# A change to a kernel

A Trainium2 kernel in raw Bass. Each change is traced through the code before it is run; then its result is given, and at the end why.

## The inputs

From the reference program:

~~~python
D_MODEL = 1024
BATCH = 1
SEQ = 256
DEPTH = 1
HEAD_DIM = 64
Q_BLOCK = 128
EPS = 1e-6
NEG = -1e30
FORCE_SCORE = 1e4
SB_HEADS = 8
SB_W = SB_HEADS * HEAD_DIM
NSA_HEADS = 8
NSA_GROUPS = 2
NSA_HPG = NSA_HEADS // NSA_GROUPS
NSA_W = NSA_HEADS * HEAD_DIM
NSA_KV_W = NSA_GROUPS * HEAD_DIM
CMP_LEN = 32
CMP_STRIDE = 16
SEL_BLOCK = 64
SEL_TOPN = 4
WINDOW = 256
HGRN_HEADS = 4
HGRN_DK = 128
HGRN_DV = 128
HGRN_K_W = HGRN_HEADS * HGRN_DK
HGRN_V_W = HGRN_HEADS * HGRN_DV
HGRN_CHUNK = 64
N_BRANCH = 3
IN_SPLITS = (SB_W, SB_W, SB_W, NSA_W, 6 * NSA_KV_W, 3 * NSA_HEADS, HGRN_K_W, HGRN_K_W, HGRN_V_W, HGRN_V_W, N_BRANCH * D_MODEL)
IN_WIDTH = sum(IN_SPLITS)
PEER_HEADS = 8
PEER_NKEYS = 128
PEER_EXPERTS = PEER_NKEYS * PEER_NKEYS
PEER_TOPK = 16
PEER_QDIM = 128
PEER_TOK_CHUNK = 128
DEPTH_2 = 2
N_A_LAYERS = DEPTH_2 // 2
N_B_LAYERS = DEPTH_2 - N_A_LAYERS
D_FF = 256 * ((8 * D_MODEL // 3 + 255) // 256)
CONV_WIDTH = 3
N_HEADS = D_MODEL // (2 * HEAD_DIM)
def setup_inputs(seed=0):
    out = dict(first_inputs(seed))
    for name, value in second_inputs(seed + 1).items():
        if name != "x":
            out[name + "_2"] = value
    return out
def setup_inputs(seed=0):
    import zlib
    import numpy as np
    out = dict(_drawn_inputs(seed))
    spreads = {}
    factors = {'norm_mix': 3.025,
     'norm_ffn': 15.169,
     'hgrn_norm': 6.316,
     'g_kv_2': 3.285,
     'g_subln_2': 50.901,
     'nsa_cmp_pe': 5.588}
    for name, (base, spread) in spreads.items():
        noise = np.random.default_rng([zlib.crc32(name.encode()), seed]).standard_normal(out[name].shape)
        drawn = base * np.exp(spread * noise) if base else spread * noise
        out[name] = jnp.asarray(drawn.astype(out[name].dtype))
    for name, factor in factors.items():
        out[name] = (out[name] * factor).astype(out[name].dtype)
    return out
~~~

## The kernel

This version passes the check below. Parts that the changes do not touch are left out, as marked.

~~~python
from contextlib import ExitStack
import concourse.bass as bass
import concourse.mybir as mybir
import numpy as np
F32, F32R = mybir.dt.float32, mybir.dt.float32r
U32 = mybir.dt.uint32
ALU = mybir.AluOpType
ACT = mybir.ActivationFunctionType
AX = mybir.AxisListType
P = 128
T, D = 256, 1024
TT = T // P
# ... lines 13 to 26 left out
LEVELS = 8
F_FF = 2816
FF_STEPS = F_FF // 256
CONV_W = 3
PANEL = 2048
PC = 256
SLOTS = 3
PE_HEADS, PE_K, PE_KEYS = 8, 16, 128
GROUP = 4
GROUPS = PE_K // GROUP
ROW = 2 * D
DIAGS = 8
LAMBDA_INIT = 0.8 - 0.6 * float(np.exp(-0.3))
DIFF_HEADS = 8
C_SBQ, C_SBK, C_SBV, C_NQ, C_CMP, C_SEL, C_WIN, C_NG = 0, 512, 1024, 1536, 2048, 2304, 2560, 2816
C_HQ, C_HF, C_HI, C_HG, C_MERGE = 2840, 3352, 3864, 4376, 4888
N_GATES = 24
def plan_panels():
    plan = []
    def add(name, count, pieces=1, words=PANEL, banks=(0, 1)):
        for j in range(count):
            b = banks[j % len(banks)] if banks else None
            plan.append((name, pieces, words, b))
    add("sb", 6)
    add("nsa_q", 2, pieces=4)
    add("nsa_kv", 3)
    add("nsa_gate", 1, words=KD * N_GATES, banks=(1,))
    add("hg", 8, banks=(1,))
    for _ in range(3):
        add("merge", 4, banks=(1, 0))
        add("branch", 2, pieces=2, banks=())
    add("w_out", 4)
    add("peer_q", 4)
    def ffn(name):
        for i in range(FF_STEPS):
            add(name, 2)
            if i:
                add(name, 1, banks=())
        add(name, 1, banks=())
    ffn("ffn0")
    add("conv_in", 12, banks=(0, 1, 2))
    add("conv_out", 4, banks=())
    ffn("ffn1")
    add("kv", 8)
    ffn("ffn2")
    add("q", 4)
    add("o", 4, banks=())
    ffn("ffn3")
    return plan
PLAN = plan_panels()
NP = len(PLAN)
FIRST = {}
for _p, _e in enumerate(PLAN):
    FIRST.setdefault(_e[0], _p)
BANK = [e[3] for e in PLAN]
WORDS = [e[2] for e in PLAN]
LANDED = [16 * sum(PLAN[q][1] for q in range(p % SLOTS, p + 1, SLOTS)) for p in range(NP)]
EVAC = [sum(b is not None for b in BANK[:p]) for p in range(NP + 1)]
XPOSE = [("mix", 4), ("hg", 2), ("peer", 4), ("f0", 4), ("conv", 4), ("f1", 4), ("kv", 4), ("attn", 4), ("diff", 4), ("f3", 4)]
XBASE = {n: sum(b for _, b in XPOSE[:k]) for k, (n, _) in enumerate(XPOSE)}
XEND = {n: XBASE[n] + b for n, b in XPOSE}
XIDX = {n: k for k, (n, _) in enumerate(XPOSE)}
_splits = [(n, 2 * b) for n, b in XPOSE]
_splits.insert(XIDX["kv"] + 1, ("f2", KD))
SBASE = {n: sum(b for _, b in _splits[:k]) for k, (n, _) in enumerate(_splits)}
SEND = {n: SBASE[n] + b for n, b in _splits}
GAIN = {n: KD * j for n, j in (("f0", 0), ("conv", 2), ("f1", 4), ("f2", 6), ("attn", 8), ("f3", 10))}
CMP_AT = KD * 12
GAIN.update(mix=P, peer=P + KD, kv=P + 2 * KD)
TAPS = P + 3 * KD
GAIN["diff"] = TAPS + CONV_W * KD
KEYS_AT = GAIN["diff"] + 1
assert CMP_AT + CMP_LEN == P
NORMS = [("mix", 2, 1 / D, 1.0), ("hg", 8, 1 / 128, 1.0), ("peer", 2, 1 / D, 1.0), ("final", 2, 1 / D, 1.0),
         ("f0", 2, 1 / D, 1.0), ("p0", 2, 1 / D, 0.5), ("conv", 2, 1 / D, 1.0), ("pc", 2, 1 / D, 1.0),
         ("f1", 2, 1 / D, 1.0), ("p1", 2, 1 / D, 0.5), ("kv", 2, 1 / D, 1.0),
         ("p2", 2, 1 / D, 0.5), ("attn", 2, 1 / D, 1.0), ("diff", 16, 1 / 128, 1.0 - LAMBDA_INIT),
         ("pa", 2, 1 / D, 1.0), ("f3", 2, 1 / D, 1.0), ("p3", 2, 1 / D, 0.5)]
NIDX = {n: k for k, (n, *_) in enumerate(NORMS)}
HEAD_NORMS = ("hg", "diff")
# ... lines 107 to 112 stand in the diff
MERGE_STEP = 6
PT_AT = T + TT * (T // CMP_STRIDE)
SMALL_LOADS = 8
def build(nc, io):
    ctx = ExitStack()
    with ctx:
        place = {}
        def sb(name, shape, dt=F32):
            place[name] = -(-nc.sbuf_base // 32) * 32
            return ctx.enter_context(nc.sbuf_tensor(name, shape, dt))
        def over(name, shape, at, skip=0):
            return nc.alloc_sbuf_tensor_at(name, shape, F32, offset=place[at] + skip)
        def sem(name):
            return ctx.enter_context(nc.semaphore(name))
        raw = [sb(f"raw{s}", [P, PANEL]) for s in range(SLOTS)]
        hi = [sb(f"hi{s}", [P, PANEL], F32R) for s in range(SLOTS)]
        lo = [sb(f"lo{s}", [P, PANEL], F32R) for s in range(SLOTS)]
        x = sb("x", [P, TT, D])
        xn = sb("xn", [P, TT, D])
        xh = sb("xh", [P, KD, T], F32R)
        xl = sb("xl", [P, KD, T], F32R)
        oh = sb("oh", [P, 3, PAIRS, T], F32R)
        ol = sb("ol", [P, 3, PAIRS, T], F32R)
        ah = sb("ah", [P, 2, T], F32R)
        al = sb("al", [P, 2, T], F32R)
        ident = sb("ident", [P, P])
        cols = sb("cols", [P, KEYS_AT + PE_KEYS])
        rowbuf = sb("rowbuf", [P, 3, P])
        gb = sb("gb", [P, D])
        minus_half = sb("minus_half", [P, 16])
        slopes = sb("slopes", [P, 8])
        ss = sb("ss", [P, len(NORMS), 16])
        rstd = sb("rstd", [P, len(NORMS), 16])
        iota16 = sb("iota16", [P, PE_K])
        ARENA = 16968
        arena = sb("arena", [P, ARENA])
        top = [0]
        def carve(*shape, at=None, dt=None):
            n = int(np.prod(shape))
            a = top[0] if at is None else at
            top[0] = a + n
            assert top[0] <= ARENA, (top[0], ARENA)
            v = arena[:, a:a + n]
            if dt is not None:
                v = v.bitcast(dt)
            if len(shape) == 2:
                v = v.rearrange("p (a b) -> p a b", a=shape[0])
            if len(shape) == 3:
                v = v.rearrange("p (a b c) -> p a b c", a=shape[0], b=shape[1])
            return v
        dist = carve(len(BLOCKS), P)
        strict = carve(P)
        level_mask = carve(LEVELS, P)
        zeros = carve(T)
        dist_c = carve(TT, CPAD)
        valid_c = carve(TT, CPAD)
        wcmp_k, wcmp_v = carve(CMP_LEN // 2, HD), carve(CMP_LEN // 2, HD)
        mixer_base = top[0]
        sb_q, sb_k, sb_v = carve(PAIRS, T), carve(PAIRS, T), carve(TT, SB_W)
        sb_u = [carve(BW) for _ in range(2)]
        sb_p = [carve(BW) for _ in range(2)]
        sb_e = [[carve(P + 1), carve(T + 1)] for _ in range(2)]
        sb_a = [carve(BW) for _ in range(2)]
        sb_pt = [carve(3, P) for _ in range(2)]
        nsa_base = top[0]
        n_q = carve(PAIRS, T)
        n_cmp = carve(2, T)
        gate_rows = carve(T)
        cmp_blk = [carve(2, CMP_LEN // 2, N_CMP) for _ in range(2)]
        vc_rows = carve(N_CMP)
        k_lev = carve(LEVELS, T, at=nsa_base)
        gm_base = top[0]
        top[0] = max(top[0], nsa_base + PAIRS * T + 3 * T + 4 * CMP_LEN // 2 * N_CMP + N_CMP)
        n_ksel, n_kwin, n_vsel, n_vwin = carve(T), carve(T), carve(TT, P), carve(TT, P)
        n_gate = carve(TT, N_GATES)
        kc, vc = carve(CPAD), carve(2, HD)
        gm = [carve(4, T, at=gm_base + 4 * T * half) for half in range(2)]
        hg_g, hg_k = carve(TT, HG_W), carve(HG_HEADS, T)
        top[0] = mixer_base
        n_sc = [carve(BW) for _ in range(4)]
        n_pt = [carve(3, P) for _ in range(4)]
# ... lines 194 to 203 left out
        a_m = [xn[:, t, :].rearrange("p (l t) -> p l t", l=LEVELS) for t in range(TT)]
# ... lines 205 to 208 left out
        home = [carve(ROW) for _ in range(6)]
        rows = [over(f"rows{j}", [P, ROW], "oh", 4 * ROW * j)[:, :] for j in range(3)]
        rows += home[1:] + home[:1]
        rows += [raw[s][:, :] for s in late]
        rows += [over(f"rows_{w}{s}", [P, ROW], f"{w}{s}")[:, :] for w in ("hi", "lo") for s in late]
        rows.append(over("rows_xh", [P, ROW], "xh")[:, :])
        EARLY = 2
        assert len(rows) == PE_K and place["ol"] == place["oh"] + 4 * 3 * PAIRS * T and place["al"] == place["ah"] + 4 * 2 * T
# ... lines 217 to 239 left out
        df_sc = [carve(BW) for _ in range(4)]
        df_pt = [carve(3, P) for _ in range(2)]
# ... lines 242 to 248 left out
        PS = ctx.enter_context(nc.psum_tensor("ps", [P, 4, 512], F32))
        ACC = ctx.enter_context(nc.psum_tensor("acc", [P, 4, 512], F32))
        def bank(b):
            return PS[:, b, :] if b < 4 else ACC[:, b - 4, :]
# ... lines 253 to 266 left out
        rows_ready = [sem(f"rows_ready{t}") for t in range(TT)]
        hg_sq, df_sq = sem("hg_sq"), sem("df_sq")
# ... lines 269 to 273 left out
        gain_used = sem("gain_used")
# ... lines 275 to 322 left out
        def _(sp):
# ... lines 324 to 392 left out
            for j in range(8):
                load(FIRST["kv"] + j, rows_1024(io["w_kv_2"], j * PC))
# ... lines 395 to 405 left out
        def _(pool):
# ... lines 407 to 415 left out
            table(g.memset(ident[:, :], 0.0))
            select(ident[:, :], [[-1, P]], 0, 1, ALU.not_equal, 1.0)
            table(g.memset(minus_half[:, :], -0.5))
            rstd_steps = [0]
            def norm_tile(name, t):
                k = NIDX[name]
                _, w, scale, factor = NORMS[k]
                c = slice(t * w // TT, (t + 1) * w // TT)
                m, rs = ss[:, k, c], rstd[:, k, c]
                pool.wait_ge(*{"hg": (hg_sq, TT * HG_HEADS), "diff": (df_sq, TT * DIFF_HEADS)}.get(name, (sumsq[t], SUMS[name])))
# ... lines 426 to 471 left out
            spread = {"hg": io["hgrn_norm"], "peer": io["norm_ffn"], "final": io["norm_final"].unsqueeze(0),
# ... lines 473 to 475 left out
            gain_free = {"peer": (h_silu, 4), "final": (gain_used, TT), "p0": (x_updated, X_AT["final"])}
            for k, (name, _) in enumerate(POSTS[1:]):
                gain_free[name] = (gain_used, TT * (k + 2))
# ... lines 479 to 482 left out
            load_gain("peer")
            norm("peer")
            def gather(n):
                pool.wait_ge(idx_ready, n + 1)
                for r in range(GROUPS):
# ... lines 488 to 495 left out
                    for k in range(r * GROUP, (r + 1) * GROUP):
                        g.indirect_dma_start(out=rows[k], out_offset=None, in_=io["peer_uv"],
# ... lines 498 to 501 left out
            for t in range(TT):
                norm_tile("final", t)
                norm_tile("f0", t)
# ... lines 505 to 515 left out
            norm("conv")
            post("pc")
            norm("f1")
            post("p1")
            norm("kv")
            post("p2")
            norm("attn")
# ... lines 523 to 532 left out
            norm("diff")
            post("pa")
            norm("f3")
            post("p3")
        @block.scalar
        def _(act):
# ... lines 539 to 547 left out
            small += [(rowbuf[GAIN[n] - P:GAIN[n] - P + KD, 1, :], src.rearrange("(c p) -> c p", p=P))
                      for n, src in (("mix", io["norm_mix"][0]), ("peer", io["norm_ffn"][0]), ("kv", io["g_kv_2"]))]
            small.append((rowbuf[GAIN["diff"] - P:KEYS_AT - P, 1, :], io["g_subln_2"]))
            small.append((rowbuf[TAPS - P:GAIN["diff"] - P, 1, :], io["w_conv_2"][0].rearrange("j (c p) -> (j c) p", p=P)))
# ... lines 552 to 557 left out
            def norm_rows(name):
                k = NIDX[name]
                wait(act, turned, XBASE[name])
                nc.scalar.activation(xn[:, 0, :], x[:, 0, :], ACT.Square, accum_out=ss[:, k, 0:1]).then_inc(sumsq[0], 1)
                act.wait_ge(rstd_ready[1], k + 1)
                nc.scalar.activation(xn[:, 1, :], x[:, 1, :], ACT.Copy, scale=rstd[:, k, 1:2]).then_inc(rows_ready[1], 1)
            def turn(name, out, gain):
                for b in range((SEND[name] - SBASE[name]) // 2):
                    if name in XBASE:
                        act.wait_ge(turned, XBASE[name] + b + 1)
                    src = ACC[:, b, :].rearrange("p (k t) -> p k t", k=2)
                    if gain is None:
                        nc.scalar.activation(out[:, 2 * b:2 * b + 2, :], src, ACT.Copy).then_inc(turned_hi, 2)
                        continue
                    for j in range(2):
                        c = GAIN[gain] + (2 * b + j if gain != "diff" else 0)
                        nc.scalar.activation(out[:, 2 * b + j, :], src[:, j, :], ACT.Copy, scale=cols[:, c:c + 1])\
                            .then_inc(turned_hi, 1)
            act.wait_ge(x_loaded, 16)
            nc.scalar.activation(xn[:, 0, :], x[:, 0, :], ACT.Square, accum_out=ss[:, NIDX["mix"], 0:1]).then_inc(sumsq[0], 1)
# ... lines 578 to 581 left out
            turn("mix", xh, "mix")
# ... lines 583 to 729 left out
            for p in range(m0 + 4, FIRST["w_out"]):
# ... lines 731 to 733 left out
                if p == m0 + 2 * MERGE_STEP - 1:
                    turn("hg", oh[:, 2, :, :], None)
# ... lines 736 to 741 left out
            norm_rows("peer")
            turn("peer", xh, "peer")
# ... lines 744 to 759 left out
            def weights(n):
                for r in range(GROUPS):
# ... lines 762 to 765 left out
                    for k in range(r * GROUP, (r + 1) * GROUP):
                        wait(act, v_used, PE_K * n + k + 1 - DIAGS)
                        nc.scalar.activation(diag[:, k % DIAGS, :], ident[:, :], ACT.Copy, scale=pe_act[:, k:k + 1]).then_inc(diag_ready, 1)
# ... lines 769 to 804 left out
            def post(name, panels):
                k, after = NIDX[name], dict(POSTS)[name]
                for t in range(TT):
                    act.wait_ge(*((branch_half, [n for n, _ in POSTS].index(name) + 1) if t == 0 else (panel_used, panels)))
# ... lines 809 to 818 left out
                nc.scalar.activation(xn[:, 0, :], x[:, 0, :], ACT.Copy, scale=rstd[:, k, 0:1]).then_inc(rows_ready[0], 1)
                turn(after, xh, after)
            split(FIRST["ffn0"] + 1)
            turn("f0", xh, "f0")
# ... lines 823 to 825 left out
            def conv(j):
# ... lines 827 to 833 left out
            peeled(act, 4, conv)
# ... lines 835 to 838 left out
            post("p1", FIRST["kv"])
            for j in range(8):
                p = FIRST["kv"] + j
# ... lines 842 to 848 left out
            turn("f2", xh, "f2")
# ... lines 850 to 868 left out
            def diff_out(h, b):
                act.wait_ge(df_out, h + 1)
                for t in range(TT):
                    wait(act, df_sq, TT * (h - 2) + t + 1)
                    nc.scalar.activation(sq_dump[:, (TT * b + t) * P:(TT * b + t + 1) * P], bank(2 + b)[:, t * P:(t + 1) * P], ACT.Square,
                                         accum_out=ss[:, NIDX["diff"], bass.ds(h + t * DIFF_HEADS, 1)]).then_inc(df_sq, 1)
# ... lines 875 to 887 left out
            turn("diff", xh, "diff")
# ... lines 889 to 894 left out
        def _(dve):
# ... lines 896 to 905 left out
            def square(rows, dump, out):
                return v.scalar_tensor_tensor(out=dump, in0=rows, scalar=1.0, in1=rows, op0=ALU.mult, op1=ALU.mult, accum_out=out)
            def norm_rows(name):
                k = NIDX[name]
                wait(dve, turned, XBASE[name])
                square(x[:, 1, :], xn[:, 1, :], ss[:, k, 1:2]).then_inc(sumsq[1], 1)
                dve.wait_ge(rstd_ready[0], k + 1)
                v.tensor_scalar(xn[:, 0, :], x[:, 0, :], rstd[:, k, 0:1], None, ALU.mult).then_inc(rows_ready[0], 1)
            def turn(name, out_hi, out_lo, gain):
                for b in range((SEND[name] - SBASE[name]) // 2):
                    dve.wait_ge(turned_hi, SBASE[name] + 2 * b + 2)
                    src = ACC[:, b, :].rearrange("p (k t) -> p k t", k=2)
                    for j in range(2):
                        c = GAIN[gain] + (2 * b + j if gain != "diff" else 0) if gain else 0
                        s = cols[:, c:c + 1] if gain else 1.0
                        v.scalar_tensor_tensor(out=out_lo[:, 2 * b + j, :], in0=src[:, j, :], scalar=s,
                                               in1=out_hi[:, 2 * b + j, :].bitcast(F32), op0=ALU.mult, op1=ALU.subtract).then_inc(turned_lo, 1)
            dve.wait_ge(x_loaded, 16)
            k = NIDX["mix"]
            square(x[:, 1, :], xn[:, 1, :], ss[:, k, 1:2]).then_inc(sumsq[1], 1)
            for t in range(TT):
                dve.wait_ge(rstd_ready[t], k + 1)
                v.tensor_scalar(xn[:, t, :], x[:, t, :], rstd[:, k, t:t + 1], None, ALU.mult).then_inc(rows_ready[t], 1)
            split(0)
            dve.wait_ge(cols_ready, 1)
            turn("mix", xh, xl, "mix")
# ... lines 932 to 1105 left out
            for t in range(TT):
                own = slice(t * HG_HEADS, (t + 1) * HG_HEADS)
                dve.wait_ge(rstd_ready[t], k + 1)
                v.tensor_tensor(heads(hg_o)[:, own], heads(hg_o)[:, own], rstd[:, k, own].unsqueeze(2).to_broadcast([P, HG_HEADS, P]), ALU.mult)\
                    .then_inc(rows_ready[t], 1)
# ... lines 1111 to 1138 left out
            for p in range(m0 + 4, FIRST["w_out"]):
# ... lines 1140 to 1146 left out
                if p == m0 + 2 * MERGE_STEP - 1:
                    turn("hg", oh[:, 2, :, :], ol[:, 2, :, :], None)
# ... lines 1149 to 1155 left out
            norm_rows("peer")
            turn("peer", xh, xl, "peer")
            dve.wait_ge(turned, XEND["peer"])
            dve.wait_ge(spread_loaded, 16 * 2)
            for t in range(TT):
                dve.wait_ge(rows_ready[t], XIDX["peer"] + 1)
                v.tensor_tensor(xn[:, t, :], xn[:, t, :], gb[:, :], ALU.mult).then_inc(gain_used, 1)
            dve.wait_ge(gain_used, TT)
# ... lines 1164 to 1238 left out
            def dots(n, t, r):
                for k in range(r * GROUP, (r + 1) * GROUP):
                    dve.wait_ge(row_landed[k], 16 * (n + 1))
                    v.scalar_tensor_tensor(out=rows[k][:, 0:D], in0=rows[k][:, 0:D], scalar=1.0, in1=xn[:, t, :], op0=ALU.mult, op1=ALU.mult,
# ... lines 1243 to 1282 left out
            for t in range(TT):
# ... lines 1284 to 1287 left out
                square(x[:, t, :], xn[:, t, :], ss[:, k, t:t + 1]).then_inc(sumsq[t], 1)
# ... lines 1289 to 1292 left out
                k = NIDX["f0"]
                square(x[:, t, :], xn[:, t, :], ss[:, k, t:t + 1]).then_inc(sumsq[t], 1)
                dve.wait_ge(rstd_ready[t], k + 1)
                v.tensor_scalar(xn[:, t, :], x[:, t, :], rstd[:, k, t:t + 1], None, ALU.mult).then_inc(rows_ready[t], 1)
            turn("f0", xh, xl, "f0")
# ... lines 1298 to 1327 left out
            def post(name):
                k, after = NIDX[name], dict(POSTS)[name]
                u = TT * (1 + [n for n, _ in POSTS].index(name))
                dve.wait_ge(spread_loaded, 16 * (SPREAD.index(name) + 1))
                dve.wait_ge(turned, XBASE[after] if after else XEND["f3"])
                for t in range(TT):
                    dve.wait_ge(sumsq[t], SUMS[name])
                    v.tensor_tensor(xn[:, t, :], ACC[:, 2 * t:2 * t + 2, :].rearrange("p b n -> p (b n)"), gb[:, :], ALU.mult).then_inc(gain_used, 1)
                    dve.wait_ge(gain_used, u + t + 1)
                    dve.wait_ge(rstd_ready[t], k + 1)
                    v.scalar_tensor_tensor(out=x[:, t, :], in0=xn[:, t, :], scalar=rstd[:, k, t:t + 1], in1=x[:, t, :],
# ... lines 1339 to 1343 left out
                square(x[:, 1, :], xn[:, 1, :], ss[:, k, 1:2]).then_inc(sumsq[1], 1)
                dve.wait_ge(rstd_ready[1], k + 1)
                v.tensor_scalar(xn[:, 1, :], x[:, 1, :], rstd[:, k, 1:2], None, ALU.mult).then_inc(rows_ready[1], 1)
                turn(after, xh, xl, after)
# ... lines 1348 to 1351 left out
            def conv(j):
# ... lines 1353 to 1376 left out
            peeled(dve, 4, conv)
# ... lines 1378 to 1382 left out
            for j in range(8):
                split(FIRST["kv"] + j + 2)
            turn("f2", xh, xl, "f2")
# ... lines 1386 to 1407 left out
                for c in range(2):
                    u = 2 * b + c
                    dve.wait_ge(df_scored, 2 * h + c + 1)
                    then(v.tensor_tensor(df_sc[u], bank(4 + u)[:, 0:BW], causal.rearrange("p n s -> p (n s)"), ALU.add))
                    v.tensor_reduce(df_mx[:, u, 0:1], df_sc[u][:, KEYS[0]], AX.X, ALU.max)
                    then(v.tensor_reduce(df_mx[:, u, 1:2], df_sc[u][:, KEYS[1]], AX.X, ALU.max))
                    v.tensor_scalar(df_mx[:, u, :], df_mx[:, u, :], -1.0, None, ALU.mult).then_inc(df_max, 1)
            def diff_mix(h, b, before):
                then = diff_links(before)
                p, q = 2 * b, 2 * b + 1
                dve.wait_ge(df_exp, 4 * h + 4)
                then(v.reciprocal(df_r[:, p:q + 1, :], df_sum[:, p:q + 1, :]))
                then(v.tensor_scalar(df_r[:, q, :], df_r[:, q, :], lam, None, ALU.mult))
                v.tensor_scalar(df_sc[p][:, KEYS[0]], df_sc[p][:, KEYS[0]], df_r[:, p, 0:1], None, ALU.mult)
                then(v.tensor_scalar(df_sc[p][:, KEYS[1]], df_sc[p][:, KEYS[1]], df_r[:, p, 1:2], None, ALU.mult))
                for t in range(TT):
                    v.scalar_tensor_tensor(out=df_sc[p][:, KEYS[t]], in0=df_sc[q][:, KEYS[t]], scalar=df_r[:, q, t:t + 1], in1=df_sc[p][:, KEYS[t]],
                                           op0=ALU.mult, op1=ALU.add).then_inc(df_mixed, 1)
            def diff_pair(i, more):
                c = 2 * DIFF_SCORE_LINKS + 2 * (DIFF_SCORE_LINKS + DIFF_MIX_LINKS) * i
                for b in range(2):
                    diff_mix(2 * i + b, b, c + b * DIFF_MIX_LINKS)
                c = c + 2 * DIFF_MIX_LINKS
                if more:
                    for b in range(2):
                        diff_scores(2 * i + 2 + b, b, c + b * DIFF_SCORE_LINKS)
            dve.wait_ge(tables, N_TABLES + 3)
            for b in range(2):
                diff_scores(b, b, b * DIFF_SCORE_LINKS)
            skewed(dve, DIFF_HEADS // 2, diff_pair)
            k = NIDX["diff"]
            heads = lambda w: w.rearrange("p t (h e) -> p (t h) e", e=P)
            dve.wait_ge(df_o_ready, DIFF_HEADS)
            for t in range(TT):
                own = slice(t * DIFF_HEADS, (t + 1) * DIFF_HEADS)
                o = heads(df_o)[:, own]
                dve.wait_ge(rstd_ready[t], k + 1)
                v.tensor_tensor(o, o, rstd[:, k, own].unsqueeze(2).to_broadcast([P, DIFF_HEADS, P]), ALU.mult).then_inc(rows_ready[t], 1)
            turn("diff", xh, xl, "diff")
            for j in range(4):
                split(FIRST["o"] + j + 2)
            post("pa")
            ffn(3)
            post("p3")
        @block.tensor
        def _(pe):
            def mm(out, l, r, first, last):
                return nc.tensor.matmul(out, l, r, start=first, stop=last)
            def begin(p, m=0, i=0):
                pe.wait_ge(lo_done, p + m * i + 1)
                if BANK[p] is not None:
                    wait(pe, evacuated, along(EVAC, p, m, i) - 1)
            def exact3(out, lh, ll, rh, rl, first, last):
                mm(out, lh, rh, first, False)
                mm(out, lh, rl, False, False)
                return mm(out, ll, rh, False, last)
            def views(p, kt):
                s = p % SLOTS
                return [w[s][:, :WORDS[p]].rearrange("p (k n) -> p k n", k=kt) for w in (hi, lo)]
            def feature_tile(p, f, out, kt=KD, rh=xh, rl=xl, stream=None):
                wh, wl = views(p, kt)
                c = slice(f * P, (f + 1) * P)
                for k in range(kt):
                    if stream:
                        pe.wait_ge(turned_lo, SBASE[stream] + k + 1)
                    last = exact3(out, wh[:, k, c], wl[:, k, c], rh[:, k, :], rl[:, k, :], k == 0, k == kt - 1)
                return last
            def token_tile(p, t, out, c=slice(0, PC), lh=xh, ll=xl, ks=range(KD)):
                wh, wl = views(p, KD)
                r = slice(t * P, (t + 1) * P)
                for k in ks:
                    last = exact3(out, lh[:, k, r], ll[:, k, r], wh[:, k, c], wl[:, k, c], k == 0, k == KD - 1)
                return last
            def panel_a(p, m=0, i=0, stream=None):
                begin(p, m, i)
                for f in range(2):
                    last = feature_tile(p, f, bank(BANK[p])[:, f * T:(f + 1) * T], stream=None if f else stream)
                last.then_inc(panel_used, 1)
            def panel_b(p, m=0, i=0, n=PC):
                begin(p, m, i)
# ... lines 1488 to 1496 stand in the diff
                        for j in range(2):
                            c = (2 * b + j) * P
                            last = nc.tensor.transpose(ACC[:, b, j * T + t * P:j * T + (t + 1) * P], rows[:, t, c:c + P], ident[:, :])
                        if t == TT - 1:
                            last.then_inc(turned, 1)
            pe.wait_ge(tables, 2)
            turn("mix", xn)
            pe.wait_ge(cols_loaded, 16 * SMALL_LOADS)
            nc.tensor.transpose(bank(3)[:, 0:P], rowbuf[:, 0, :], ident[:, :])
            nc.tensor.transpose(bank(3)[:, P:KEYS_AT], rowbuf[0:KEYS_AT - P, 1, :], ident[0:KEYS_AT - P, 0:KEYS_AT - P])
            nc.tensor.transpose(bank(3)[:, KEYS_AT:KEYS_AT + PE_KEYS], rowbuf[:, 2, :], ident[:, :]).then_inc(cols_turned, 1)
            h0, m0 = FIRST["hg"], FIRST["merge"]
            def by_token(p):
                return p in (2, 5) or (h0 <= p < m0 and (p - h0) % 4 >= 2)
            def fill(p, parts=(0, 1)):
                if 0 in parts:
                    pe.wait_ge(lo_done, p + 1)
                    wait(pe, evacuated, EVAC[p] - (0 if h0 <= p <= m0 else 1))
                b = bank(BANK[p])
                for part in parts:
                    own = slice(part * T, (part + 1) * T)
                    if by_token(p):
                        last = token_tile(p, part, b[:, own])
                    elif FIRST["nsa_kv"] < p < FIRST["nsa_gate"] and part:
                        for t in range(TT):
                            last = token_tile(p, t, b[:, T + t * P:T + (t + 1) * P], slice(P, 2 * P))
                    else:
                        last = feature_tile(p, part, b[:, own])
                if 1 in parts:
                    last.then_inc(panel_used, 1)
            panel_a(0, stream="mix")
            fill(1)
            fill(2)
            pe.wait_ge(tables, SB_TABLES)
            def sb_pair(i):
                j = 3 * (i // 2)
                pe.wait_ge(evacuated, EVAC[j + 1] + 1)
                for a in range(2):
                    r = slice(a * HD, (a + 1) * HD)
                    wait(pe, sb_sig, 4 * i + 2 * a - 2)
                    for n, (t, sk) in enumerate(BLOCKS):
                        out = bank(4 + a)[:, n * P:(n + 1) * P]
                        last = mm(out, sb_q[r, i, t * P:(t + 1) * P], sb_k[r, i, sk * P:(sk + 1) * P], True, t != sk)
                        if t == sk:
                            last = mm(out, ident[:, :], strict, False, True)
                    last.then_inc(sb_scored, 1)
                fill(3 + 2 * i)
                for a in range(2):
                    pe.wait_ge(sb_attn, 2 * i + a + 1)
                    wait(pe, sb_pt_ready, 2 * i + a - 1)
                    for n in range(len(BLOCKS)):
                        last = nc.tensor.transpose(bank(6 + a)[:, n * P:(n + 1) * P], sb_a[a][:, n * P:(n + 1) * P], ident[:, :])
                    last.then_inc(sb_turned, 1)
                fill(4 + 2 * i)
                pe.wait_ge(evacuated, EVAC[j + 2] + 1)
                wait(pe, o_lo, i)
                for a in range(2):
                    r = slice(a * HD, (a + 1) * HD)
                    val = slice(i * P + a * HD, i * P + (a + 1) * HD)
                    pe.wait_ge(sb_pt_ready, 2 * i + a + 1)
                    mm(bank(3)[r, 0:P], sb_v[:, 0, val], sb_pt[a][:, 0, :], True, True)
                    mm(bank(3)[r, P:T], sb_v[:, 0, val], sb_pt[a][:, 1, :], True, False)
                    mm(bank(3)[r, P:T], sb_v[:, 1, val], sb_pt[a][:, 2, :], False, True).then_inc(sb_out, 1)
            for i in range(PAIRS):
                sb_pair(i)
            q0, c0, g0 = FIRST["nsa_q"], FIRST["nsa_kv"], FIRST["nsa_gate"]
            begin(g0)
            wh, wl = views(g0, KD)
            for k in range(KD):
                last = exact3(bank(BANK[g0])[0:N_GATES, 0:T], wh[:, k, :], wl[:, k, :], xh[:, k, :], xl[:, k, :], k == 0, k == KD - 1)
            last.then_inc(panel_used, 1)
            def nsa_scores(h, i, a):
                r = slice(a * HD, (a + 1) * HD)
                for br, key in enumerate((n_ksel, n_kwin)):
                    wait(pe, n_max, 2 * h - 3 + br)
                    for t in range(TT):
                        last = mm(bank(4 + 2 * a + br)[:, KEYS[t]], n_q[r, i, t * P:(t + 1) * P], key[r, 0:(t + 1) * P], True, True)
                    last.then_inc(n_scored, 1)
            def nsa_cmp_scores(i):
                wait(pe, n_pt_ready, 8 * i)
                for a in range(2):
                    r = slice(a * HD, (a + 1) * HD)
                    for t in range(TT):
                        last = mm(cmp_bank(a)[:, t * CPAD:(t + 1) * CPAD], n_q[r, i, t * P:(t + 1) * P], kc[r, 0:CPAD], True, True)
# ... lines 1581 to 1587 left out
            for g in range(2):
                if g:
                    pe.wait_ge(evacuated, EVAC[h0])
                    for t in range(TT):
                        last = nc.tensor.transpose(bank(BANK[g0])[:, T + t * N_GATES:T + (t + 1) * N_GATES],
                                                   gate_rows[0:N_GATES, t * P:(t + 1) * P], ident[0:N_GATES, 0:N_GATES])
                    last.then_inc(gate_turned, 1)
                r = slice(g * HD, (g + 1) * HD)
                for w, weights in enumerate((wcmp_k, wcmp_v)):
                    for l in range(CMP_LEN // 2):
                        last = mm(bank(2 + w)[r, 0:N_CMP], weights[:, l, :], cmp_blk[g][:, w, l, :], l == 0, l == CMP_LEN // 2 - 1)
# ... lines 1599 to 1602 left out
            nc.tensor.transpose(bank(2)[0:N_CMP, T:T + P], vc_rows, ident[:, :]).then_inc(n_kc, 1)
            pe.wait_ge(n_kc_ready, 3)
            nsa_cmp_scores(0)
            def nsa_turn(h, i, a):
# ... lines 1607 to 1609 left out
                for br in range(2):
                    pe.wait_ge(n_scaled[a], 4 * i + 2 * br + 2)
                    for n in range(len(BLOCKS)):
                        out = bank(0)[:, n * P:(n + 1) * P] if not br else bank(2)[:, T + n * P:T + (n + 1) * P] if n < 2 else bank(3)[:, PT_AT:PT_AT + P]
                        last = nc.tensor.transpose(out, n_sc[2 * br + a][:, n * P:(n + 1) * P], ident[:, :])
                    last.then_inc(n_turned, 1)
                for t in range(TT):
                    last = nc.tensor.transpose(bank(3)[0:CPAD, t * P:(t + 1) * P], n_scc[:, a, t, :], ident[:, :])
                last.then_inc(n_turned, 1)
            def nsa_sum(h, i, a):
                pe.wait_ge(n_pt_ready, 8 * i + 8)
                r = slice(a * HD, (a + 1) * HD)
                for t in range(TT):
                    out = bank(2)[r, t * P:(t + 1) * P]
                    mm(out, vc[0:CPAD, a, :], n_ptc[0:CPAD, a, t, :], True, False)
                    for br, val in enumerate((n_vsel, n_vwin)):
                        pt = n_pt[2 * br + a]
                        for s in range(t + 1):
                            last = mm(out, val[:, s, r], pt[:, t + s, :], False, br == 1 and s == t)
# ... lines 1629 to 1643 left out
            def hg_head(i):
                if i == 0:
                    pe.wait_ge(o_lo, 2 * PAIRS)
                for l in range(LEVELS):
                    pe.wait_ge(h_lev, 18 * i + 2 * l + 2)
                    for t in range(TT):
                        c = slice(t * P, (t + 1) * P)
                        mm(ACC[:, 2 * t + l // 4, (l % 4) * P:(l % 4 + 1) * P], k_lev[:, l, c], q_lev[:, l, c], True, True)
                pe.wait_ge(h_lev, 18 * i + 18)
                wait(pe, h_cross, i)
                mm(bank(3)[:, 0:P], k_x, q_x, True, True).then_inc(h_scored, 1)
                fill(m0 + 2 + i // 2, (i % 2,))
                wait(pe, h_o_ready, i)
                for t in range(TT):
                    pe.wait_ge(h_masked, 2 * i + t + 1)
                    out = bank(2)[:, t * P:(t + 1) * P]
                    for l in range(LEVELS):
                        last = mm(out, a_m[t][:, l, :], hg_i[:, t, i * P:(i + 1) * P], l == 0, l == LEVELS - 1 and t == 0)
                pe.wait_ge(h_cross, i + 1)
                mm(out, a_x, hg_i[:, 0, i * P:(i + 1) * P], False, True).then_inc(h_out, 1)
# ... lines 1664 to 1672 left out
            for p in range(m0 + 4, FIRST["w_out"]):
# ... lines 1674 to 1679 left out
                if p == m0 + 2 * MERGE_STEP - 1:
                    pe.wait_ge(m_mul, 3)
                    turn("hg", hg_o)
# ... lines 1683 to 1685 left out
                pe.wait_ge(m_lo, n + 1)
                token_tile(p, 0, bank(BANK[p])[:, 0:PC], ks=ks)
            token_tile(p, 1, bank(BANK[p])[:, PC:2 * PC]).then_inc(panel_used, 1)
            for j in range(1, 4):
                panel_b(p + j)
            turn("peer", xn)
            def peer_scores(out, t, heads):
                for h in heads:
                    for a in range(2):
                        r = slice(a * HD, (a + 1) * HD)
                        last = mm(out[:, 2 * a + h // 4, (h % 4) * P:(h % 4 + 1) * P], pe_q[r, h, t * P:(t + 1) * P], cols[r, KEYS_AT:KEYS_AT + PE_KEYS], True, True)
                last.then_inc(pe_scored, 1)
            def first_scores(j):
                pe.wait_ge(evacuated, EVAC[FIRST["peer_q"]] + j + 1)
                wait(pe, pe_sc_ready, 2 * j)
                peer_scores(ACC, 0, (2 * j, 2 * j + 1))
            for j in range(4):
                panel_a(FIRST["peer_q"] + j, stream=None if j else "peer")
                if j == 0:
                    first_scores(0)
                if j > 1:
                    first_scores(j - 1)
            first_scores(3)
            peer_scores(PS, 1, range(PE_HEADS))
            pe.wait_ge(pe_sc_ready, PE_HEADS)
            for t in range(TT):
                def expert_sums(n, first=False, final=False):
                    for k in range(PE_K):
                        pe.wait_ge(diag_ready, PE_K * n + k + 1)
                        pe.wait_ge(row_landed[k], 16 * (n + 1))
                        for half in range(2):
                            last = mm(ACC[:, 2 * t + half, :], diag[:, k % DIAGS, :], rows[k][:, D + half * 512:D + (half + 1) * 512],
                                      first and k == 0, final and k == PE_K - 1)
                        last.then_inc(v_used, 1)
                n0 = t * PE_HEADS
                expert_sums(n0, first=True)
                with pe.Fori(n0 + 1, n0 + PE_HEADS - 1) as n:
                    expert_sums(n)
                expert_sums(n0 + PE_HEADS - 1, final=True)
            def ffn(f):
                p0 = FIRST[f"ffn{f}"]
                def down(p, i, m=0, r=0, first=False, final=False):
                    begin(p, m, r)
                    pe.wait_ge(ff_lo, FF_STEPS * f + i + 1)
                    wh, wl = views(p, 2)
                    uh, ul = (fh, fl) if final else (ah, al)
                    for t in range(TT):
                        for half in range(2):
                            for k in range(2):
                                c, w = slice(t * P, (t + 1) * P), slice(half * 512, (half + 1) * 512)
                                last = exact3(ACC[:, 2 * t + half, :], uh[:, k, c], ul[:, k, c], wh[:, k, w], wl[:, k, w],
                                              first and k == 0, final and k == 1)
                        if final and t == 0:
                            last.then_inc(branch_half, 1)
                    last.then_inc(panel_used, 1)
                panel_a(p0, stream=f"f{f}")
                panel_a(p0 + 1)
                panel_a(p0 + 2)
                panel_a(p0 + 3)
                down(p0 + 4, 0, first=True)
                with pe.Fori(2, FF_STEPS) as i:
                    panel_a(p0 + 2, 3, i - 1)
                    panel_a(p0 + 3, 3, i - 1)
                    down(p0 + 4, i - 1, 3, i - 1)
                down(p0 + 3 * FF_STEPS - 1, FF_STEPS - 1, final=True)
            def project(name, lh, ll, late=None):
                for j in range(4):
                    p = FIRST[name] + j
                    begin(p)
                    own = slice((j % 2) * PC, (j % 2 + 1) * PC)
                    early = 0
                    if j == 0 and late is not None:
                        early = KD - 2
                        for t in range(TT):
                            token_tile(p, t, ACC[:, 2 * t + j // 2, own], lh=lh, ll=ll, ks=range(early))
                        pe.wait_ge(*late)
                    for t in range(TT):
                        last = token_tile(p, t, ACC[:, 2 * t + j // 2, own], lh=lh, ll=ll, ks=range(early, KD))
                        if j == 3 and t == 0:
                            last.then_inc(branch_half, 1)
# ... lines 1766 to 1776 stand in the diff
                for w in range(3):
                    panel_a(FIRST["conv_in"] + w, 3, j, stream="conv" if w == 0 and isinstance(j, int) else None)
            peeled(pe, 4, conv)
            pe.wait_ge(cv_lo, 3)
            project("conv_out", yh, yl, late=(cv_lo, 4))
            turn_after("pc")
            ffn(1)
            turn_after("p1")
            for j in range(4):
                panel_a(FIRST["kv"] + j, stream=None if j else "kv")
            for j in range(4, 8):
                panel_b(FIRST["kv"] + j)
            ffn(2)
            turn_after("p2")
            for j in range(4):
                panel_a(FIRST["q"] + j, stream=None if j else "attn")
            def diff_scores(h, b):
                pe.wait_ge(df_staged, 2 * h + 2)
                for c in range(2):
                    u, r = 2 * b + c, slice(c * HD, (c + 1) * HD)
                    wait(pe, df_max, 2 * h - 3 + c)
                    for t in range(TT):
                        last = mm(bank(4 + u)[:, KEYS[t]], df_qs[r, b, t * P:(t + 1) * P], df_ks[r, b, 0:(t + 1) * P], True, True)
                    last.then_inc(df_scored, 1)
            def diff_turn(h, b):
                pe.wait_ge(df_mixed, 2 * h + 2)
                wait(pe, df_pt_ready, h - 1)
                for n in range(len(BLOCKS)):
                    last = nc.tensor.transpose(bank(b)[:, n * P:(n + 1) * P], df_sc[2 * b][:, n * P:(n + 1) * P], ident[:, :])
                last.then_inc(df_turned, 1)
            def diff_values(h, b):
                pe.wait_ge(df_pt_ready, h + 1)
                wait(pe, df_o_ready, h - 1)
                out = bank(2 + b)
                val = lambda s: df_v[:, s, bass.ds(h * P, P)]
                mm(out[:, 0:P], df_pt[b][:, 0, :], val(0), True, True)
                mm(out[:, P:2 * P], df_pt[b][:, 1, :], val(0), True, False)
                mm(out[:, P:2 * P], df_pt[b][:, 2, :], val(1), False, True).then_inc(df_out, 1)
            def diff_pair(i, more):
                if more:
                    for b in range(2):
                        diff_scores(2 * i + 2 + b, b)
                for b in range(2):
                    diff_turn(2 * i + b, b)
                for b in range(2):
                    diff_values(2 * i + b, b)
            for b in range(2):
                diff_scores(b, b)
            skewed(pe, DIFF_HEADS // 2, diff_pair)
            turn("diff", df_o)
            pe.wait_ge(turned_lo, SEND["diff"])
            project("o", xh, xl)
            turn_after("pa")
            ffn(3)
def kernel(**inputs):
    import concourse.bacc as bacc
    from concourse.bass_utils import run_bass_kernel_spmd
    nc = bacc.Bacc("TRN2", target_bir_lowering=False, num_devices=1)
    arrays, io = {}, {}
    inputs["peer_uv"] = np.concatenate([np.asarray(inputs.pop(w))[0] for w in ("peer_u", "peer_v")], axis=1)
    for name, a in inputs.items():
        a = np.ascontiguousarray(a)
        arrays[f"in_{name}"] = a
        io[name] = nc.dram_tensor(f"in_{name}", a.shape, mybir.dt.from_np(a.dtype), kind="ExternalInput").ap()
    io["out"] = nc.dram_tensor("out_0", (1, T, D), F32, kind="ExternalOutput").ap()
    build(nc, io)
    r = run_bass_kernel_spmd(nc, [arrays], core_ids=[0])
    return r.results[0]["out_0"]
~~~

## The check

Each version is built for the chip and then run in the instruction-level simulator with its race detector on. The run must end, and the outputs must be finite and agree with the reference within bounds. A version can fail by a data race, a semaphore race, a deadlock, NaN or inf, wrong values, a read of memory that it has not written, or a refusal by the build. The simulator fills memory that was never written with NaN and refuses most reads of bytes that still belong to an earlier tile.

## Change 1, to the kernel above

~~~diff
--- before.py
+++ after.py
@@ -107,6 +107,7 @@
 SUMS = {n: sum(m not in HEAD_NORMS for m, *_ in NORMS[:k + 1]) for k, (n, *_) in enumerate(NORMS)}
 SPREAD = ["hg", "peer", "final", "p0", "pc", "p1", "p2", "pa", "p3"]
 X_AT = {n: 2 * (k + 1) for k, n in enumerate(["peer", "final", "p0", "pc", "p1", "p2", "pa", "p3"])}
+AWAKE = {"peer": 10, "f0": 28, "conv": 24, "f1": 18, "kv": 24, "attn": 24, "f3": 18}
 POSTS = [("p0", "conv"), ("pc", "f1"), ("p1", "kv"), ("p2", "attn"), ("pa", "f3"), ("p3", None)]
 UNITS = TT * PE_HEADS
 SB_TABLES, N_TABLES = 10, 42
@@ -1488,9 +1489,15 @@
                 for t in range(TT):
                     last = token_tile(p, t, bank(BANK[p])[:, t * n:(t + 1) * n], slice(0, n))
                 last.then_inc(panel_used, 1)
-            def turn(name, rows):
+            def stay_awake(n):
+                for _ in range(n):
+                    mm(bank(3)[:, 0:P], ident[:, :], ident[:, :], True, True)
+            def turn(name, rows, free=None):
                 if SBASE[name]:
                     pe.wait_ge(turned_lo, SBASE[name])
+                stay_awake(AWAKE.get(name, 0))
+                if free:
+                    pe.wait_ge(*free)
                 for t in range(TT):
                     pe.wait_ge(rows_ready[t], XIDX[name] + 1)
                     for b in range(XEND[name] - XBASE[name]):
@@ -1766,11 +1773,8 @@
                     last.then_inc(panel_used, 1)
             def turn_after(post):
                 k = [n for n, _ in POSTS].index(post)
-                pe.wait_ge(gain_used, TT * (k + 2))
-                turn(POSTS[k][1], xn)
-            for t in range(TT):
-                pe.wait_ge(rows_ready[t], XIDX["f0"] + 1)
-            turn("f0", xn)
+                turn(POSTS[k][1], xn, (gain_used, TT * (k + 2)))
+            turn("f0", xn, (rows_ready[1], XIDX["f0"] + 1))
             ffn(0)
             turn_after("p0")
             def conv(j):
~~~

### Trace

1. The hunks in order.
 - Hunk 1 adds the table `AWAKE`, keyed by `peer`, `f0`, `conv`, `f1`, `kv`, `attn` and `f3`, with counts 10 to 28.
 - Hunk 2 adds `stay_awake(n)`: n matmuls of `ident` by `ident` into `bank(3)[:, 0:P]`, which is `PS[:, 3, 0:128]`. `turn` gains `free`. Its order becomes the `turned_lo` wait, the dummies, the `free` wait, then the `rows_ready` loop.
 - Hunk 3 moves the `gain_used` wait of `turn_after` into `free`. It also replaces the two `rows_ready` waits before `f0` by `free=(rows_ready[1], XIDX["f0"] + 1)`.

2. Names and operands. `AWAKE` is a module constant, read in the builder. `.get(name, 0)` gives 0 for `mix`, `hg` and `diff`. `ident` is float32 [128, 128] in SBUF and the output is [128, 128] float32 in one PSUM bank. That is 512 bytes of a 2 KiB bank, within the limit of 512 columns. `mm(out, ident[:, :], strict, False, True)` already uses `ident` as a plain float32 stationary operand. `ident` was finished before `pe.wait_ge(tables, 2)`, which the tensor queue passes before `turn("mix")`. All later turns follow on that queue, so the operand is written. No SBUF or PSUM is allocated.

3. Waits moved in `turn_after`. Before: `gain_used`, `turned_lo`, `rows_ready[0]`, transposes. After: `turned_lo`, dummies, `gain_used`, `rows_ready[0]`, transposes. For `p0`, k = 0, so the value is 2·2 = 4, and for `pa`, k = 4, it is 12, both unchanged. The first write to ACC still stands behind every wait it had. Only the dummies stand ahead of `gain_used`, and they touch no ACC bank: `bank(b)` gives `PS` for b < 4.

4. Does `f0` lose a wait? Tile 0's transposes write columns 0:128 and 256:384 of all four ACC banks, including banks 2 and 3 that hold tile 1's expert sums. Those sums must therefore be consumed before tile 0 begins. `free` waits for `rows_ready[1]` at `XIDX["f0"] + 1` = 5. The loop at t = 0 then waits for `rows_ready[0]` at 5 before the first transpose. Both old waits still precede the first ACC write; only their order is exchanged, and neither is consumed by waiting. No deadlock arises, since the vector loop raises `rows_ready[0]` and then `rows_ready[1]` without needing `f0`'s transposes.

5. Could the early dummies hang the queue? They wait on nothing and increment nothing, so `turned`, `panel_used` and `evacuated` keep their counts. The `turned_lo` wait is the one `turn` already had. A wait moved ahead of `gain_used` could matter only if `gain_used` fed `turned_lo` through this queue. `SBASE[name]` counts earlier turns, which are already issued. For `kv` it is 40 after mix 8, hg 4, peer 8, f0 8, conv 8 and f1 8, wait: that sum is 44.

6. Correcting step 5: 8 + 4 + 8 + 8 + 8 + 8 = 44, so `SBASE["kv"]` is 44. For `attn`, kv adds 8 and the inserted `f2` adds `KD` = 8, giving 60. The `f2` increments come from `turn("f2", xh, xl, "f2")` on the vector queue, which reads ACC with no new transpose. They precede ffn2's panels, so they are due before `turn_after("p2")`. The conclusion stands.

7. Is anything live in bank 3 when the dummies run? This is the main danger. PSUM collides by bank and quadrant, so any reader still in bank 3 is a race, and `start=True` clears the written bits of the whole bank.
 - `peer`: the last printed uses are `mm(bank(3)[:, 0:P], k_x, q_x, ...)` and the NSA transposes. The cross score becomes `a_x`, and `pe.wait_ge(h_cross, i + 1)` for the last head precedes the matmul reading `a_x`. So its reader is done. `w_out` panels use banks 0 and 1. The merge branch's output bank is in omitted lines; it cannot be named. Its products feed the `m_lo` splits, though, and `pe.wait_ge(m_lo, n + 1)` is passed before `turn("peer")`.
 - `f0`: `peer_scores(PS, 1, range(PE_HEADS))` writes heads into all of `PS`, bank 3 included. Does `pe.wait_ge(pe_sc_ready, PE_HEADS)` cover its reading? By `wait(pe, pe_sc_ready, 2 * j)` that value 8 counts tile 0's heads only, so it does not.

8. Following the open part of step 7. Before `f0` the tensor queue runs `expert_sums` for n = 0 (first), 1 to 6 in the loop, 7, then 8, 9 to 14, and 15. At n = 15 it waits `diag_ready` at 16·15 + 15 + 1 = 256 and `row_landed[k]` at 16·16 = 256. Rows of unit 15 are gathered only after `pool.wait_ge(idx_ready, n + 1)` = 16, whose indices come from tile 1's last head scores. The scores must have been read to give those indices. So the reads of `PS` by tile 1's selection precede the last expert sum, and the dummies follow it. The selection lines themselves are left out, but the data dependence closes it.

9. The remaining turns, on bank 3.
 - `conv`, `f1`, `kv`, `attn`: ffn panels use banks 0 and 1, `conv_in` uses 0, 1 and 2 from `banks=(0, 1, 2)`, `kv` and `q` use 0 and 1. `down` and `project` write ACC. No printed PE output of these phases lands in bank 3.
 - `f3`: `diff_values` with b = 1 writes `bank(3)`. The scalar engine's squares of `bank(2 + b)` raise `df_sq`; Pool waits for `TT * DIFF_HEADS` = 16 before `rstd`. The vector queue waits `df_o_ready` at 8, scales and raises `rows_ready`, for which `turn("diff")` waits. Both readers finish before `f3`'s dummies.
 - Scalar `post` squares ACC into a destination in lines 809 to 818, left out. A dump into bank 3 would collide, since the dummies now run ahead of `gain_used`; the printed lines do not show one. Printed squares dump to `xn` or `sq_dump`.

10. Successive dummies overwrite the same 128 columns. The Trainium skill states that matmuls start and complete in program order, so PSUM writes land in issue order, and these share one full-array tile. Each has `start=True`, so nothing accumulates and the values stay 0 or 1. No open accumulation group sits in bank 3 at any of the seven points. Later writers, such as tile 0 of `diff_values` and `PS` scores for tile 1, open with `start` True and overwrite. In particular `mm(out[:, P:2 * P], df_pt[b][:, 1, :], val(0), True, False)` begins its own group.

11. Weighing. The ACC waits are kept in full, counters are unchanged, operands are legal and bank 3 is idle at each printed point. The riskiest access is the `f0` dummies over tile 1's scores, closed by `pe.wait_ge(diag_ready, PE_K * n + k + 1)` at n = 15 with the gather chain. What remains is an unseen scratch use of bank 3 in omitted scalar or vector lines, which would be a race. The forecast is a pass.

Verdict before the run: it passes the check (chance of passing: 88 in 100).

### Result

The version passed the check. It also gave the right result on a Trainium2 chip.

## Why change 1 passed

A near version failed with a data race:

~~~text
PsumBankConflict: PSUM bank conflict (core 0): Activation READ(ps) and the earlier PE WRITE(ps) both use PSUM bank 3, partitions 0-31, and nothing orders them: the earlier instruction is PE instruction #8886 and engine Activation is only synchronized with PE instructions through #8878.
Prior Instruction I-11496 :  PE Matmult out=[dt.float32@ps_set+1536:[[2048, 128], [1, 128]]] in=[dt.float32@ident_set:[[128, 128], [1, 128]], dt.float32@ident_set:[[128, 128], [1, 128]]] start_tensor_calc=True stop_tensor_calc=True tile_size=(128, 128) tile_position=(0, 0) 
[cut]
~~~

From that version to this one:

~~~diff
--- before.py
+++ after.py
@@ -108,5 +108,5 @@
 SPREAD = ["hg", "peer", "final", "p0", "pc", "p1", "p2", "pa", "p3"]
 X_AT = {n: 2 * (k + 1) for k, n in enumerate(["peer", "final", "p0", "pc", "p1", "p2", "pa", "p3"])}
-AWAKE = {"peer": 10, "f0": 28, "conv": 24, "f1": 18, "kv": 24, "attn": 24, "diff": 8, "f3": 18}
+AWAKE = {"peer": 10, "f0": 28, "conv": 24, "f1": 18, "kv": 24, "attn": 24, "f3": 18}
 POSTS = [("p0", "conv"), ("pc", "f1"), ("p1", "kv"), ("p2", "attn"), ("pa", "f3"), ("p3", None)]
 UNITS = TT * PE_HEADS
~~~

The weakest place is bank 3 around the diff heads. `diff_values` with b = 1 writes `bank(3)`, and the scalar engine squares it in `diff_out`, reading `bank(2 + b)`. `stay_awake` writes `bank(3)[:, 0:P]` behind only the `turned_lo` wait of `turn`, which does not cover that read. The near version had `"diff": 8`. Its message names an ident-by-ident matmul at `ps_set+1536` (three banks of 512 words, so bank 3) against an Activation read, with Activation synchronized with PE only through #8878. The write is #8886, eight later, which fits the last of the eight dummies; the read is cut off, so that it is the last odd head's read is likely.

Here `AWAKE` has no `diff` key, so `AWAKE.get(name, 0)` emits none there. The next dummies, before `f3`, come after `turn("diff", df_o)`. That turn waits `rows_ready`, which the vector engine raises after `rstd_ready`, which Pool raises after `df_sq` reaches `TT * DIFF_HEADS` = 16: every square is done. The deciding rule, that two engines on one bank and quadrant must be ordered, comes from the message, and the Trainium skill's page on PSUM agrees. The moved waits still precede every ACC write.

The trace in hindsight. The forecast was right. Step 9 decided it: bank 3's diff readers are finished through `df_sq` and `df_o_ready` before `f3`'s dummies; step 2 had noted that `diff` gets 0.

Step 4 is false in "`XIDX["f0"] + 1` = 5" and "`rows_ready[0]` at 5": `f0` is fourth in `XPOSE`, index 3, so both values are 4. Step 5's "`SBASE[name]` ... `kv` it is 40" is false: 44, as step 6 corrects.

Step 7's merge part rests on left-out lines, as does step 8's reading of the selection, closed by data dependence. Step 9's doubt on `post`'s dump and step 11's on unseen scratch use of bank 3 are settled by the pass, which reports no conflict.

To carry over. When dummy matmuls are added to a PSUM bank that the kernel also uses, check at each call site that the last reader of that bank on another engine is ordered before them by a wait already passed on the tensor queue.
